# A change to a kernel

A Trainium2 kernel in raw Bass for eight cores. Each change is traced through the code before it is run; then its result is given, and at the end why.

## The inputs

From the reference program:

~~~python
D_MODEL = 1024
BATCH = 1
SEQ = 1024
DEPTH = 1
N_META = 16
BLOCK_Q = 128
HEAD_DIM = 64
N_HEADS_DIFF = 8
DIFF_V_DIM = 2 * HEAD_DIM
D_QK_DIFF = 2 * N_HEADS_DIFF * HEAD_DIM
D_DIFF = N_HEADS_DIFF * DIFF_V_DIM
N_HEADS_SB = 16
D_SB = N_HEADS_SB * HEAD_DIM
D_FF = 4 * D_MODEL
ROPE_THETA = 10000.0
EPS = 1e-6
IN_SIZES = [D_QK_DIFF, D_QK_DIFF, D_DIFF, D_SB, D_SB, D_SB, D_MODEL, D_MODEL]
D_IN = sum(IN_SIZES)
kernel_name = "hybrid_diffattn_stickbreaking_gated"
_drawn_inputs = setup_inputs
def setup_inputs(seed: int = 0) -> dict:
    key = jax.random.key(seed)
    ks = jax.random.split(key, 16)
    nrm = jax.random.normal
    f32 = jnp.float32
    return {
        "x": nrm(ks[0], (BATCH, SEQ, D_MODEL), f32),
        "meta_tokens": nrm(ks[1], (N_META, D_MODEL), f32),
        "norm_mix_g": 1.0 + 0.02 * nrm(ks[2], (DEPTH, D_MODEL), f32),
        "w_in": nrm(ks[3], (DEPTH, D_MODEL, D_IN), f32) * D_MODEL ** -0.5,
        "lambda_q1": 0.1 * nrm(ks[4], (DEPTH, HEAD_DIM), f32),
        "lambda_k1": 0.1 * nrm(ks[5], (DEPTH, HEAD_DIM), f32),
        "lambda_q2": 0.1 * nrm(ks[6], (DEPTH, HEAD_DIM), f32),
        "lambda_k2": 0.1 * nrm(ks[7], (DEPTH, HEAD_DIM), f32),
        "subln_g": 1.0 + 0.02 * nrm(ks[8], (DEPTH, DIFF_V_DIM), f32),
        "w_out_a": nrm(ks[9], (DEPTH, D_DIFF, D_MODEL), f32) * D_DIFF ** -0.5,
        "w_out_b": nrm(ks[10], (DEPTH, D_SB, D_MODEL), f32) * D_SB ** -0.5,
        "w_out": nrm(ks[11], (DEPTH, D_MODEL, D_MODEL), f32) * D_MODEL ** -0.5,
        "norm_mlp_g": 1.0 + 0.02 * nrm(ks[12], (DEPTH, D_MODEL), f32),
        "w_up": nrm(ks[13], (DEPTH, D_MODEL, D_FF), f32) * D_MODEL ** -0.5,
        "w_down": nrm(ks[14], (DEPTH, D_FF, D_MODEL), f32) * D_FF ** -0.5,
        "norm_final_g": 1.0 + 0.02 * nrm(ks[15], (D_MODEL,), f32),
    }
def setup_inputs(seed=0):
    import zlib
    import numpy as np
    out = dict(_drawn_inputs(seed))
    spreads = {}
    factors = {'norm_mix_g': 3.14,
     'lambda_k1': 4.285,
     'lambda_q2': 4.548,
     'subln_g': 18.262,
     'norm_mlp_g': 10.147,
     'norm_final_g': 22.929}
    for name, (base, spread) in spreads.items():
        noise = np.random.default_rng([zlib.crc32(name.encode()), seed]).standard_normal(out[name].shape)
        drawn = base * np.exp(spread * noise) if base else spread * noise
        out[name] = __import__('jax').numpy.asarray(drawn.astype(out[name].dtype))
    for name, factor in factors.items():
        out[name] = (out[name] * factor).astype(out[name].dtype)
    return out
~~~

## The kernel

This version passes the check below. Parts that the changes do not touch are left out, as marked.

~~~python
from contextlib import ExitStack
import itertools
import math
import numpy as np
import concourse.bass as bass
from concourse import mybir
F32 = mybir.dt.float32
F32R = mybir.dt.float32r
ALU = mybir.AluOpType
ACT = mybir.ActivationFunctionType
AXX = mybir.AxisListType.X
CORES = 8
P = 128
BANK = 512
D = 1024
KT = D // P
META = 16
SEQ = 1024
L = META + SEQ
ROWS = SEQ // CORES
HD = 64
# ... lines 22 to 29 left out
KEY_TILES = SEQ // P + 1
TILE_GROUP = 3
GROUPS = KEY_TILES // TILE_GROUP
# ... lines 33 to 37 left out
FIRST_GATE = UNITS * UNIT_SLOTS
N_SLOTS = FIRST_GATE + GATE_PRODUCTS * GATE_SLOTS
RAW, RING = 3, 4
GATE_RAW = RAW + 2
# ... lines 42 to 46 left out
P_Q, P_KA, P_KB, P_V, PRODUCTS = 0, 1, 4, 7, 16
WIDE = 4 * BANK
RAW2, RING2 = 8, 4
HEADS = ("A0", "A1", "B0", "B1")
SCORE_BUF = {"A0": 0, "A1": 1, "B0": 2, "B1": 1}
REST_BUF = {"B0": 3, "B1": 4}
TURN_BUF = {"A": 0, "B0": 2, "B1": 1}
# ... lines 54 to 58 left out
LAST_VALUES = 13
# ... lines 60 to 108 left out
        for kind, what, g in items:
            yield UNITS, (n, 1), kind, UNITS - 1, what, g
ITEMS = list(pe_items())
TURN_NO = {(w, x, g): n for n, (_, _, k, w, x, g) in enumerate([i for i in ITEMS if i[2] == "turn"])}
PROB_NO = {k: n for n, k in enumerate([k for k in TURN_NO if k[1] != "q"])}
VALUE_NO = {(w, x, g): n for n, (_, _, k, w, x, g) in enumerate([i for i in ITEMS if i[2] == "values"])}
# ... lines 115 to 119 left out
def words(ap):
    return ap.bitcast(F32)
class Scratch:
# ... lines 123 to 131 left out
    def sb(self, name, shape, dt=F32):
        return self.ctx.enter_context(self.nc.sbuf_tensor(name, shape, dt))
    def sem(self, name):
        self.used.append(self.nc.alloc_semaphore(name))
        return self.used[-1]
    def sems(self, name, n):
        return [self.sem(f"{name}{i}") for i in range(n)]
def stage_attend(nc, ps, a, hn_hi, hn_lo, outs, o_ssum, o_gain, cos, sin, ident, wide_raw, wide_loaded):
    with Scratch(nc) as s:
        hq_hi, hq_lo = s.sb("hq_hi", [P, KT, ROWS], F32R), s.sb("hq_lo", [P, KT, ROWS], F32R)
        w_raw = s.sb("w_raw", [P, RAW, SLOT])
        w_hi, w_lo = s.sb("w_hi", [P, RING, SLOT], F32R), s.sb("w_lo", [P, RING, SLOT], F32R)
# ... lines 144 to 152 stand in the diff
        o_part = s.sb("o_part", [P, 2, P])
        q_raw, q_sin = (o_part[:, i, :].rearrange("p (h c) -> p h c", h=2) for i in range(2))
        ones = s.sb("ones", [P, 1])
        mx, neg_max, z_sum = s.sb("mx", [P, 2]), s.sb("neg_max", [P, 2]), s.sb("z_sum", [P, 2])
        z_inv, z_coef = s.sb("z_inv", [P, 2]), s.sb("z_coef", [P, 1])
        n_ssum, n_rstd = s.sb("n_ssum", [P, KEY_TILES + 1]), s.sb("n_rstd", [P, KEY_TILES + 1])
        minus_half = s.sb("minus_half", [P, 1])
        lam_in = s.sb("lam_in", [P, 4, HD])
        lam_s, neg_lam = s.sb("lam_s", [P, 8]), s.sb("neg_lam", [P, 1])
        x_loaded, g_loaded, squared = s.sems("x_loaded", KEY_TILES + 1), s.sem("g_loaded"), s.sem("squared")
        mean_eps, rooted = s.sem("mean_eps"), s.sem("rooted")
        scaled, n_turned = s.sem("scaled"), s.sem("n_turned")
        n_hi_done, n_lo_done = s.sem("n_hi_done"), s.sem("n_lo_done")
        ident_zeroed, ident_made, zeroed = s.sem("ident_zeroed"), s.sem("ident_made"), s.sem("zeroed")
        tables, q_tables, lam_loaded = s.sem("tables"), s.sem("q_tables"), s.sem("lam_loaded")
        lam_step, lam_exp = s.sem("lam_step"), s.sem("lam_exp")
        w_loaded = s.sems("w_loaded", GATE_RAW)
        w_hi_done, w_lo_done, w_used = s.sem("w_hi_done"), s.sem("w_lo_done"), s.sem("w_used")
        q_done, ka_done, kb_done, v_done = s.sem("q_done"), s.sem("ka_done"), s.sem("kb_done"), s.sem("v_done")
        q_copied, ka_copied = s.sem("q_copied"), s.sem("ka_copied")
        q_step, q_roped = s.sem("q_step"), s.sem("q_roped")
        swapped = s.sems("swapped", 2)
        sin_done, cos_done, ka_added = s.sem("sin_done"), s.sem("cos_done"), s.sem("ka_added")
        ka_hi_done, ka_lo_done = s.sem("ka_hi_done"), s.sem("ka_lo_done")
        kb_hi_done, kb_lo_done = s.sem("kb_hi_done"), s.sem("kb_lo_done")
        v_hi_done, v_lo_done = s.sem("v_hi_done"), s.sem("v_lo_done")
        scored, masked, maxed, shifted = s.sem("scored"), s.sem("masked"), s.sem("maxed"), s.sem("shifted")
        exped, z_inverted, z_coefed, mixed = s.sem("exped"), s.sem("z_inverted"), s.sem("z_coefed"), s.sem("mixed")
# ... lines 181 to 186 stand in the diff
        norm_tiles = ["meta"] + list(range(SEQ // P)) + ["q"]
        x_bufs = [mask[:, 0:D], att[:, 0, 0:D], att[:, 1, 0:D], att[:, 2, 0:D], att[:, 3, 0:D], outs[:, 0, :], outs[:, 1, :],
                  cos[:, 0:D], sin[:, 0:D], att[:, 4, 0:D]]
        gain = rope[:, :, :].rearrange("p a c -> p (a c)")[:, 0:D]
        junk = s.sb("junk", [P, D])
        def norm_place(t):
            return (0, ROWS) if t == "q" else (0, META) if t == "meta" else (META + t * P, P)
        def normed(n, low, half):
# ... lines 195 to 197 left out
        def product_no(u, p):
            return PRODUCT_NO[u, p]
        def slot_no(u, i):
            return UNIT_SLOTS * u + (i if u else FIRST_SLOTS[i])
        def raw(n):
            at, before = (n % RAW, 0) if n < FIRST_GATE else ((n - FIRST_GATE) % GATE_RAW, FIRST_GATE)
            count = (n - before) // (GATE_RAW if before else RAW) + 1 + (before // RAW if at < RAW else 0)
            place = w_raw[:, at, :] if at < RAW else (rope[:, :, :].rearrange("p a c -> p (a c)"), mask)[at - RAW][:, 0:SLOT]
            return place, w_loaded[at], 16 * count
        def slot_used(n):
            if n >= FIRST_GATE:
                g, i = divmod(n - FIRST_GATE, GATE_SLOTS)
                return (gate_done, g + 1) if i == GATE_SLOTS - 1 else (w_used, 2 * UNITS + (GATE_SLOTS - 1) * g + i + 1)
            u, i = divmod(n, UNIT_SLOTS)
            if u == 0:
# ... lines 213 to 220 stand in the diff
            return w_lo[:, slot % RING, k * n:(k + 1) * n]
        with nc.Block() as block:
            @block.sync
            def _(sp):
# ... lines 225 to 277 left out
            def _(pe):
                def turn_tokens(n):
                    m = norm_place(norm_tiles[n])[1]
                    pe.wait_ge(scaled, n + 1)
                    for half in range(2):
                        if n >= 2:
                            pe.wait_ge(n_lo_done, 2 * (n - 2) + half + 1)
                        for x in range(4):
                            kt = half * 4 + x
                            mm = pe.transpose(ps[:, N_BANKS[n % 2][half], x * P:x * P + m],
                                              x_bufs[n][0:m, kt * P:(kt + 1) * P], ident[0:m, 0:m])
                        mm.then_inc(n_turned, 1)
                def wait_bank(u, p):
                    no = product_no(u, p) - 3
# ... lines 292 to 304 left out
                def queries(u, half):
# ... lines 306 to 308 left out
                    for k in range(4 * half, 4 * half + 4):
# ... lines 310 to 312 left out
                        mm = pe.matmul(out, x_hi, hi(slot, k % 4, 2 * P), start=False, stop=(k == KT - 1))
                    mm.then_inc(q_done if half else w_used, 1)
                def gate_slot(n):
# ... lines 316 to 320 left out
                    for j in range(2):
# ... lines 322 to 325 left out
                        mm = pe.matmul(out, x_hi, hi(slot, j, BANK), start=False, stop=(k == KT - 1))
                    mm.then_inc(gate_done if i == GATE_SLOTS - 1 else w_used, 1)
                def keys(u, b, c, half):
# ... lines 329 to 333 left out
                    for k in range(4 * half, 4 * half + 4):
# ... lines 335 to 337 left out
                        mm = pe.matmul(out, hi(slot, k, P), x_hi, start=False, stop=(k == KT - 1))
                    if half:
                        mm.then_inc((ka_done, kb_done)[b], 1)
                def values(u, t, half):
# ... lines 342 to 346 left out
                    for k in range(4 * half, 4 * half + 4):
# ... lines 348 to 350 left out
                        mm = pe.matmul(out, x_hi, hi(slot, k % 4, 2 * P), start=False, stop=(k == KT - 1))
# ... lines 352 to 370 left out
                def scores(u, head):
                    b, h = HEADS.index(head) // 2, HEADS.index(head) % 2
                    no = len(HEADS) * u + HEADS.index(head)
# ... lines 374 to 386 left out
                def turn(u, what, g):
                    no = TURN_NO[u, what, g]
                    if no:
                        pe.wait_ge(t_lo_done, no)
                    if what == "q":
                        pe.wait_ge(q_roped, u + 1)
                        for n in range(len(HEADS)):
                            mm = pe.transpose(ps[:, T_BANK, n * P:(n + 1) * P], q_twice[:, n, :, :].rearrange("p x c -> p (x c)"), ident[:, :])
                        mm.then_inc(turned, 1)
# ... lines 396 to 398 left out
                    elif g == 0:
                        pe.wait_ge(taken, 2 * u + (1 if what == "B0" else 2))
                    for x in range(TILE_GROUP):
                        k0 = key_col(g * TILE_GROUP + x)
                        mm = pe.transpose(ps[:, T_BANK, x * P:(x + 1) * P], att[:, TURN_BUF[what], k0:k0 + P], ident[:, :])
                    mm.then_inc(turned, 1)
                def weigh(u, what, g):
                    ring = PROB_NO[u, what, g] % 2
                    pe.wait_ge(t_lo_done, TURN_NO[u, what, g] + 1)
                    if what == "A":
                        pe.wait_ge(v_lo_done, KEY_TILES * u + TILE_GROUP * (g + 1))
# ... lines 410 to 425 stand in the diff
                turn_tokens(1)
                for t in range(KEY_TILES):
                    pe.wait_ge(n_lo_done, 2 * (t + 1))
                    part(0, P_V + t, 0)
                    part(0, P_V + t, 1)
# ... lines 431 to 435 left out
                for u in range(UNITS + 1):
                    for p, half in itertools.product(range(PRODUCTS if u else P_V), range(2)):
# ... lines 438 to 441 left out
                        while item is not None and item[:2] == (u, (p, half)):
                            _, _, kind, unit, what, g = item
# ... lines 444 to 451 left out
            def _(act):
# ... lines 453 to 486 left out
                def copy_keys(u, c):
# ... lines 488 to 493 left out
                    act.activation(rope[:, j % 2, 0:n], ps[:, product_no(u, P_KA + c) % 3, 0:n], ACT.Copy).then_inc(ka_copied, 1)
                def keys_a_high(u, c):
# ... lines 496 to 500 left out
                    act.activation(k_stack[0][1][HD:P, k0:k0 + n], rope[HD:P, j % 2, 0:n], ACT.Copy).then_inc(ka_hi_done, 1)
                def keys_b_high(u, c):
# ... lines 503 to 506 left out
                    bank = ps[:, product_no(u, P_KB + c) % 3, 0:n]
                    act.activation(k_stack[1][0][0:HD, k0:k0 + n], bank[0:HD, :], ACT.Copy)
                    act.activation(k_stack[1][1][HD:P, k0:k0 + n], bank[HD:P, :], ACT.Copy).then_inc(kb_hi_done, 1)
                def values_high(u, t):
                    m = META if t == 0 else P
                    act.wait_ge(v_done, KEY_TILES * u + t + 1)
                    if u:
# ... lines 514 to 520 stand in the diff
                    if what == "q":
                        if u:
                            act.wait_ge(scored, 3 * len(HEADS) * u)
                        act.activation(qt_hi[:, :], ps[:, T_BANK, :], ACT.Copy).then_inc(t_hi_done, 1)
                        return
# ... lines 526 to 532 stand in the diff
                                   accum_out=z_sum[:, h:h + 1]).then_inc(exped, 1)
                def sigmoids(u, head):
                    z, rest = SCORE_BUF[head], REST_BUF[head]
                    act.wait_ge(masked, 3 * (len(HEADS) * u + HEADS.index(head) + 1))
                    if head == "B1" and u:
                        act.wait_ge(taken, 2 * u)
# ... lines 539 to 551 stand in the diff
                    values_high(u, 5)
                    sigmoids(u, "B0")
                    values_high(u, 6)
                    turned_high(u, "A", 0)
                    values_high(u, 7)
                    turned_high(u, "A", 1)
                    sigmoids(u, "B1")
                    values_high(u, 8)
                def out_square(u):
                    act.wait_ge(o_summed, u + 1)
                    act.activation(o_part[:, 0, :], outs[:, 0, u * P:(u + 1) * P], ACT.Square, accum_out=o_ssum[:, u:u + 1]).then_inc(o_squared, 1)
# ... lines 563 to 607 left out
                turned_high(0, "A", 1)
                keys_a_high(1, 2)
                turned_high(0, "A", 2)
                keys_b_high(1, 1)
                turned_high(0, "B0", 0)
                keys_b_high(1, 2)
                turned_high(0, "B0", 1)
                split(slot_no(2, S_Q))
# ... lines 616 to 627 stand in the diff
                values_phase(1)
                for u in range(2, UNITS):
                    w, first = u - 1, UNIT_SLOTS * u
                    turned_high(w, "A", 2)
# ... lines 632 to 644 left out
                    split(first + UNIT_SLOTS)
                    keys_a_high(u, 1)
                    turned_high(w, "B1", 0)
# ... lines 648 to 653 stand in the diff
                    split(first + UNIT_SLOTS + 1)
# ... lines 655 to 660 stand in the diff
                    out_square(w)
                    values_phase(u)
                w, first = UNITS - 1, FIRST_GATE
                turned_high(w, "A", 2)
                split(first + 2)
                split(first + 3)
                for n in range(N_SLOTS - FIRST_GATE):
                    for kind, what, group in GATE_ITEMS.get(n, []):
# ... lines 669 to 676 stand in the diff
            @block.vector
            def _(dve):
                def scale(n):
                    m = norm_place(norm_tiles[n])[1]
                    dve.wait_ge(rooted, n + 1)
                    dve.scalar_tensor_tensor(out=x_bufs[n][0:m, :], in0=x_bufs[n][0:m, :], scalar=n_rstd[0:m, n:n + 1],
                                             in1=gain[0:m, :], op0=ALU.mult, op1=ALU.mult).then_inc(scaled, 1)
                def tokens_low(n):
                    m = norm_place(norm_tiles[n])[1]
                    for half in range(2):
                        dve.wait_ge(n_hi_done, 2 * n + half + 1)
                        dve.tensor_tensor(normed(n, 1, half),
                                          ps[:, N_BANKS[n % 2][half], :].rearrange("p (k c) -> p k c", c=P)[:, :, 0:m],
                                          normed(n, 0, half), ALU.subtract).then_inc(n_lo_done, 1)
                def split(n):
# ... lines 692 to 694 left out
                    dve.tensor_tensor(w_lo[:, n % RING, :], raw(n)[0], w_hi[:, n % RING, :], ALU.subtract).then_inc(w_lo_done, 1)
# ... lines 696 to 699 left out
                def add_sin(u, c):
# ... lines 701 to 703 left out
                    dve.tensor_tensor(rope[:, j % 2, 0:n], rope[:, j % 2, 0:n], rope[:, 2 + j % 2, 0:n], ALU.add).then_inc(ka_added, 1)
                def stack_low(b, src, k0, n):
                    for h in range(2):
                        own, other = slice(h * HD, (h + 1) * HD), slice((1 - h) * HD, (2 - h) * HD)
                        stack = k_stack[b][h]
                        last = dve.tensor_tensor(stack[other, k0:k0 + n], src[own, :], stack[own, k0:k0 + n], ALU.subtract)
# ... lines 710 to 714 left out
                def keys_b_low(u, c):
                    j, (k0, n) = 3 * u + c, K_CHUNKS[c]
                    dve.wait_ge(kb_hi_done, j + 1)
                    stack_low(1, ps[:, product_no(u, P_KB + c) % 3, 0:n], k0, n).then_inc(kb_lo_done, 1)
# ... lines 719 to 725 stand in the diff
                    if what == "q":
# ... lines 727 to 733 stand in the diff
                    if u and head == "A1":
                        dve.wait_ge(turned, TURN_NO[u - 1, "B1", GROUPS - 1] + 1)
                    if u and head == "A0":
                        dve.wait_ge(taken, 2 * u)
                    if u and head == "B0":
                        dve.wait_ge(turned, TURN_NO[u - 1, "B0", GROUPS - 1] + 1)
                    if head == "B1":
                        dve.wait_ge(mixed, u + 1)
                    for c, (k0, n) in enumerate(K_CHUNKS):
                        dve.wait_ge(scored, 3 * no + c + 1)
                        dve.scalar_tensor_tensor(out=att[:, buf, k0:k0 + n], in0=ps[:, S_BANKS[c], 0:n], scalar=SCALE,
                                                 in1=mask[:, strict + k0:strict + k0 + n], op0=ALU.mult, op1=ALU.add).then_inc(masked, 1)
                def row_max(u, h):
                    dve.wait_ge(masked, 3 * (len(HEADS) * u + h + 1))
                    dve.reduce_max(mx[:, h:h + 1], att[:, h, :], AXX).then_inc(maxed, 1)
                    dve.wait_ge(maxed, 2 * u + h + 1)
                    dve.tensor_scalar(neg_max[:, h:h + 1], mx[:, h:h + 1], -1.0, None, ALU.mult).then_inc(shifted, 1)
                def mix(u):
                    dve.wait_ge(exped, 2 * u + 2)
                    dve.reciprocal(z_inv[:, :], z_sum[:, :]).then_inc(z_inverted, 1)
                    dve.wait_ge(z_inverted, u + 1)
                    dve.tensor_scalar(z_coef[:, :], z_inv[:, 1:2], z_sum[:, 0:1], neg_lam[:, 0:1], ALU.mult, ALU.mult).then_inc(z_coefed, 1)
                    dve.wait_ge(z_coefed, u + 1)
                    dve.scalar_tensor_tensor(out=att[:, 0, :], in0=att[:, 1, :], scalar=z_coef[:, 0:1], in1=att[:, 0, :],
                                             op0=ALU.mult, op1=ALU.add).then_inc(mixed, 1)
                def scan(u, head):
                    no = 2 * u + (0 if head == "B0" else 1)
                    dve.wait_ge(split_b, 2 * no + 2)
                    r = att[:, REST_BUF[head], :][:, ::-1]
# ... lines 763 to 772 stand in the diff
                    values_low(u, 2)
                    values_low(u, 3)
# ... lines 775 to 781 left out
                    turned_low(u, "A", 0)
                    values_low(u, 7)
# ... lines 784 to 790 stand in the diff
                    scale(n)
                    if n:
# ... lines 793 to 798 left out
                for t in (KEY_TILES - 2, KEY_TILES - 1):
# ... lines 800 to 803 left out
                for n in range(2):
                    dve.tensor_tensor(lam_in[:, 2 * n, :], lam_in[:, 2 * n, :], lam_in[:, 2 * n + 1, :], ALU.mult).then_inc(lam_step, 1)
                    dve.wait_ge(lam_step, 2 * n + 1)
                    dve.reduce_sum(lam_s[:, n:n + 1], lam_in[:, 2 * n, :], AXX).then_inc(lam_step, 1)
                dve.wait_ge(lam_exp, 1)
                dve.tensor_scalar(lam_s[:, 4:5], lam_s[:, 2:3], LAM_INIT, None, ALU.add).then_inc(lam_step, 1)
# ... lines 810 to 854 left out
                turned_low(0, "A", 2)
# ... lines 856 to 859 left out
                keys_b_low(1, 2)
                turned_low(0, "B0", 1)
# ... lines 862 to 875 stand in the diff
                    turned_low(w, "A", 2)
                    split(first + S_KA)
# ... lines 878 to 892 left out
                    keys_a_low(u, 1)
                    turned_low(w, "B1", 0)
# ... lines 895 to 901 stand in the diff
                    split(first + UNIT_SLOTS + 1)
                    add_mask(u, "A0")
# ... lines 904 to 924 stand in the diff
                    m = norm_place(norm_tiles[n])[1]
                    pool.wait_ge(squared, n + 1)
                    pool.tensor_scalar(n_ssum[0:m, n:n + 1], n_ssum[0:m, n:n + 1], 1.0 / D, EPS, ALU.mult, ALU.add).then_inc(mean_eps, 1)
                    pool.wait_ge(mean_eps, n + 1)
                    pool.tensor_tensor(n_rstd[0:m, n:n + 1], n_ssum[0:m, n:n + 1], minus_half[0:m, :], ALU.pow).then_inc(rooted, 1)
                def rotate_queries(u):
# ... lines 931 to 933 left out
                    pool.tensor_tensor(q_twice[:, 0:2, 0, :], q_raw, cos_q[:, :].unsqueeze(1).broadcast_to([P, 2, HD]), ALU.mult).then_inc(q_step, 1)
                    for x in range(2):
                        pool.tensor_tensor(t2[:, :, x, :], q2[:, :, 1 - x, :], s2[:, x, :].unsqueeze(1).broadcast_to([P, 2, HD // 2]),
                                           ALU.mult).then_inc(q_step, 1)
                    pool.wait_ge(q_step, 3 * u + 3)
                    pool.tensor_tensor(q_twice[:, 0:2, 1, :], q_twice[:, 0:2, 0, :], q_sin, ALU.add)
                    pool.tensor_tensor(q_twice[:, 0:2, 0, :], q_twice[:, 0:2, 0, :], q_sin, ALU.add).then_inc(q_roped, 1)
# ... lines 941 to 975 left out
def stage_finish(nc, ps, a, outs, o_ssum, o_gain, gates, ident, wide_raw, w_loaded, out, stored):
    FC = D_FF // BANK
    def halves(x, g):
# ... lines 979 to 985 stand in the diff
    for f in range(1, FC):
        steps += halves("up", f) if f > 1 else []
        steps += [("half", "dn", f - 1, 0)] + turn_of("r", f) + [("half", "dn", f - 1, 1)]
    steps += halves("dn", FC - 1)
    turn_no = {t[1:3]: n for n, t in enumerate([t for t in steps if t[0] == "turn"])}
    using = [t[1:] for t in steps if t[0] == "half"]
    slot_of = {t: n for n, t in enumerate(using)}
    product_no = {t[:2]: n for n, t in enumerate([t for t in using if t[0] != "dn" and t[2] == 0])}
    N = len(using)
    ROWS_OF = {"ub": "ob", "ua": "oa", "wo": "m", "up": "hm"}
    T_BANKS, D_BANKS = (4, 5), (6, 7)
    with Scratch(nc) as s:
        w_hi, w_lo = s.sb("f_hi", [P, RING2, WIDE], F32R), s.sb("f_lo", [P, RING2, WIDE], F32R)
        x_rows, gain, last_gain = s.sb("f_x", [P, D]), s.sb("f_gain", [P, D]), s.sb("f_last_gain", [P, D])
        o_mean, o_root, o_rstd = s.sb("f_o_mean", [P, UNITS]), s.sb("f_o_root", [P, UNITS]), s.sb("f_o_rstd", [P, UNITS])
        merged = s.sb("f_merged", [P, D])
        y = merged
        ssum, rstd = s.sb("f_ssum", [P, 2]), s.sb("f_rstd", [P, 2])
        relu, r = s.sb("f_relu", [P, 2, BANK]), s.sb("f_r", [P, 2, BANK])
        gated = r[:, 0, :]
        wide = {x: [s.sb(f"f_{x}t{i}", [P, n * P], F32R) for i in range(2)] for x, n in (("oa", KT), ("ob", KT), ("r", KT))}
        wide["m"], wide["hm"] = wide["ob"], wide["oa"]
        w_hi_done, w_lo_done, w_used = s.sem("f_w_hi_done"), s.sem("f_w_lo_done"), s.sem("f_w_used")
# ... lines 1009 to 1020 stand in the diff
                return []
            first = at
            while steps[first][0] == "turn":
                first -= 1
            return [slot_of[steps[first][1:]] + RING2]
        for x, g, i in using:
            last = x != "dn" and i == 1
            count += not last
            slot_used.append((done, product_no[x, g] + 1) if last else (w_used, count))
# ... lines 1030 to 1035 left out
        def turned_rows(x, g, i):
            c = g % 2 * BANK
            return wide[x][i][:, c:c + BANK]
        with nc.Block() as block:
            @block.sync
            def _(sp):
# ... lines 1042 to 1055 left out
            def _(pe):
                def turn(x, g):
                    no = turn_no[x, g]
# ... lines 1059 to 1066 left out
                    elif x == "r":
                        pe.wait_ge(emptied, product_no["up", g] + 1)
                    src = r[:, g % 2, :] if x == "r" else source[x][:, g * BANK:(g + 1) * BANK]
                    for i in range(4):
                        mm = pe.transpose(ps[:, T_BANKS[no % 2], i * P:(i + 1) * P], src[:, i * P:(i + 1) * P], ident[:, :])
                    mm.then_inc(turned, 1)
                def half(x, g, i):
                    slot = slot_of[x, g, i]
                    ring = slot % RING2
                    if x == "dn":
                        bank, rows, tiles = ps[:, D_BANKS[i], :], "r", g
                        first, last = g == 0, g == FC - 1
                    else:
                        bank, rows, tiles = ps[:, product_no[x, g] % 4, :], ROWS_OF[x], i
# ... lines 1081 to 1087 stand in the diff
                    pe.wait_ge(*split_done(slot))
                    x_hi, x_lo = turned_rows(rows, tiles, 0), turned_rows(rows, tiles, 1)
                    for k in range(4):
                        kc, wc = slice(k * P, (k + 1) * P), slice(k * BANK, (k + 1) * BANK)
                        pe.matmul(bank, x_hi[:, kc], w_lo[:, ring, wc], start=(first and k == 0), stop=False)
                        pe.matmul(bank, x_lo[:, kc], w_hi[:, ring, wc], start=False, stop=False)
                        mm = pe.matmul(bank, x_hi[:, kc], w_hi[:, ring, wc], start=False, stop=(last and k == 3))
                    mm.then_inc(slot_used[slot][0], 1)
# ... lines 1096 to 1101 left out
            def _(act):
# ... lines 1103 to 1109 left out
                def high(x, g):
                    no, dst = turn_no[x, g], turned_rows(x, g, 0)
                    act.wait_ge(turned, no + 1)
                    if x == "m":
                        act.wait_ge(done, product_no["ub", 1] + 1)
                    if x == "hm":
                        act.wait_ge(done, product_no["ua", 1] + 1)
                    if x == "r" and g >= 2:
                        act.wait_ge(*slot_used[slot_of["dn", g - 2, 1]])
                    if x == "oa":
                        act.activation(dst, ps[:, T_BANKS[no % 2], :], ACT.Copy, scale=o_gain[:, 0:1]).then_inc(hi_done, 1)
                    else:
                        act.activation(dst, ps[:, T_BANKS[no % 2], :], ACT.Copy).then_inc(hi_done, 1)
                def row_norm(n):
                    act.wait_ge(added, 2 * n + 2)
                    junk = ps[:, 6 - 6 * n:8 - 6 * n, :].rearrange("p b c -> p (b c)")
                    if n:
                        act.wait_ge(emptied, len(product_no))
                    act.activation(junk, x_rows[:, :], ACT.Square, accum_out=ssum[:, n:n + 1]).then_inc(squared, 1)
                    act.wait_ge(meaned, n + 1)
                    act.activation(rstd[:, n:n + 1], ssum[:, n:n + 1], ACT.Sqrt).then_inc(rooted, 1)
                def rectify(f):
                    no = product_no["up", f]
                    act.wait_ge(done, no + 1)
# ... lines 1134 to 1149 stand in the diff
                        high(x, g)
                    elif x == "up" and i == 1:
                        rectify(g)
                    for n in splits_behind(at):
# ... lines 1154 to 1156 left out
            def _(dve):
                def split(n):
# ... lines 1159 to 1161 left out
                    dve.tensor_tensor(low_part(n), wide_raw(n), high_part(n), ALU.subtract).then_inc(w_lo_done, 1)
                def low(x, g):
                    no, dst, hi = turn_no[x, g], turned_rows(x, g, 1), turned_rows(x, g, 0)
                    dve.wait_ge(hi_done, no + 1)
                    if x == "oa":
                        dve.scalar_tensor_tensor(out=dst, in0=ps[:, T_BANKS[no % 2], :], scalar=o_gain[:, 0:1], in1=hi,
                                                 op0=ALU.mult, op1=ALU.subtract).then_inc(lo_done, 1)
                    else:
                        dve.tensor_tensor(dst, ps[:, T_BANKS[no % 2], :], hi, ALU.subtract).then_inc(lo_done, 1)
                def empty(x, g):
                    no = product_no[x, g]
# ... lines 1173 to 1182 left out
                    elif x == "wo":
                        if g == 0:
                            dve.wait_ge(x_loaded, 16)
                        dve.tensor_tensor(x_rows[:, c], bank, x_rows[:, c], ALU.add).then_inc(emptied, 1)
                        dve.wait_ge(emptied, no + 1)
                        dve.sem_inc(added, 1)
                    else:
# ... lines 1190 to 1192 left out
                        dve.scalar_tensor_tensor(out=r[:, g % 2, :], in0=bank, scalar=0.0, in1=relu[:, g % 2, :],
                                                 op0=ALU.max, op1=ALU.mult).then_inc(emptied, 1)
                def row_rstd(n):
                    dve.wait_ge(squared, n + 1)
                    dve.tensor_scalar(ssum[:, n:n + 1], ssum[:, n:n + 1], 1.0 / D, EPS, ALU.mult, ALU.add).then_inc(meaned, 1)
                    dve.wait_ge(rooted, n + 1)
                    dve.reciprocal(rstd[:, n:n + 1], rstd[:, n:n + 1]).then_inc(inverted, 1)
                    dve.wait_ge(inverted, n + 1)
                def row_scale(n, row_gain, c):
# ... lines 1202 to 1209 stand in the diff
                dve.wait_ge(o_inverted, 1)
                oa = outs[:, 0, :].rearrange("p (h c) -> p h c", c=P)
                dve.tensor_tensor(oa, oa, o_rstd[:, :].unsqueeze(2).broadcast_to([P, UNITS, P]), ALU.mult).then_inc(o_normed, 1)
# ... lines 1213 to 1220 stand in the diff
                            row_rstd(0)
                            row_scale(0, gain, slice(0, D))
                        low(x, g)
                    elif x != "dn" and i == 1:
                        empty(x, g)
                    for n in splits_behind(at):
                        split(n)
                for half in range(2):
# ... lines 1229 to 1231 left out
                    dve.tensor_tensor(x_rows[:, c], ps[:, D_BANKS[half], :], x_rows[:, c], ALU.add).then_inc(added, 1)
# ... lines 1233 to 1235 left out
def build(nc, a, out):
    with ExitStack() as keep:
        ps = keep.enter_context(nc.psum_tensor("banks", [P, 8, BANK], F32))
        ident = keep.enter_context(nc.sbuf_tensor("ident", [P, P], F32))
# ... lines 1240 to 1242 left out
        outs = keep.enter_context(nc.sbuf_tensor("outs", [P, 2, D], F32))
# ... lines 1244 to 1262 left out
        both = w[:, :, [qa, qb], u].reshape(2, 4, P, 2 * P)
        slots += [both[i].transpose(1, 0, 2).reshape(P, SLOT) for i in range(2)]
        slots += [w[:, :, k, u].transpose(1, 0, 2).reshape(P, SLOT) for k in (ka, kb)]
        both = w[:, :, [va, vb], u].reshape(2, 4, P, 2 * P)
# ... lines 1267 to 1313 left out
~~~

## The check

Each version is built for the chip and then run in the instruction-level simulator with its race detector on. The run must end, and the outputs must be finite and agree with the reference within bounds. A version can fail by a data race, a semaphore race, a deadlock, NaN or inf, wrong values, a read of memory that it has not written, or a refusal by the build. The simulator fills memory that was never written with NaN and refuses most reads of bytes that still belong to an earlier tile.

## Change 1, to the kernel above

~~~diff
--- before.py
+++ after.py
@@ -144,9 +144,9 @@
         k_stack = [[s.sb(f"k_stack{b}{h}", [P, L], F32R) for h in range(2)] for b in range(2)]
         rope = s.sb("rope", [P, 4, K_CHUNKS[0][1]])
         mask = s.sb("mask", [P, L + 1])
-        v = s.sb("v", [P, KEY_TILES, 2, 2, P], F32R)
+        v = s.sb("v", [P, KEY_TILES, 4, 2, HD], F32R)
         att = s.sb("att", [P, 5, L])
-        at_hi, at_lo = s.sb("at_hi", [P, 2, TILE_GROUP * P], F32R), s.sb("at_lo", [P, 2, TILE_GROUP * P], F32R)
+        at = s.sb("at", [P, 2, 2, TILE_GROUP * P], F32R)
         q_twice = s.sb("q_twice", [P, 4, 2, HD])
         cos_q, sin_q = s.sb("cos_q", [P, HD]), s.sb("sin_q", [P, HD])
         qt_hi, qt_lo = s.sb("qt_hi", [P, 4 * P], F32R), s.sb("qt_lo", [P, 4 * P], F32R)
@@ -181,6 +181,7 @@
         split_b, scanned, taken = s.sem("split_b"), s.sem("scanned"), s.sem("taken")
         turned, t_hi_done, t_lo_done = s.sem("turned"), s.sem("t_hi_done"), s.sem("t_lo_done")
         valued, o_parted, o_summed, o_squared = s.sem("valued"), s.sem("o_parted"), s.sem("o_summed"), s.sem("o_squared")
+        b_folded, b_shifted, b_summed = s.sem("b_folded"), s.sem("b_shifted"), s.sem("b_summed")
         gate_done, gate_copied = s.sem("gate_done"), s.sem("gate_copied")
         S_BANKS, T_BANK, O_BANK = (4, 5, 6), 3, 7
         N_BANKS = ((6, 7), (4, 5))
@@ -213,8 +214,10 @@
                 i = FIRST_ORDER[i]
             return {S_Q: (w_used, 2 * u + 1 if u else 2), S_Q + 1: (q_done, u + 1), S_KA: (ka_done, 3 * u + 3), S_KB: (kb_done, 3 * u + 3),
                     S_V: (w_used, 2 * u + 2 if u else 1), S_V + 1: (v_done, KEY_TILES * (u + 1))}[i]
-        def b_sums(x):
-            return ps[:, O_BANK, 2 * P:4 * P].rearrange("p (h x c) -> p h x c", h=2, x=2)[:, :, x, :]
+        def head_a(x):
+            return ps[:, O_BANK, 0:2 * P].rearrange("p (h x c) -> p h x c", h=2, x=2)[:, :, x, :]
+        def fold_place(h):
+            return junk[:, (2 * h) * P:(2 * h + 1) * P], junk[0:HD, (2 * h + 1) * P:(2 * h + 2) * P]
         def hi(slot, k, n):
             return w_hi[:, slot % RING, k * n:(k + 1) * n]
         def lo(slot, k, n):
@@ -410,16 +413,18 @@
                     if what == "A" and g == 0:
                         if u:
                             pe.wait_ge(o_summed, u)
+                    if what != "A" and g == 0 and (u or what == "B1"):
+                        pe.wait_ge(b_folded, 2 * u + int(what[1]))
                     for x in range(TILE_GROUP):
-                        t = g * TILE_GROUP + x
+                        t, q = g * TILE_GROUP + x, slice(x * P, (x + 1) * P)
                         if what == "A":
-                            out, val = ps[:, O_BANK, 0:2 * P], v[:, t, 0, :, :].rearrange("p x c -> p (x c)")
+                            out, val = ps[:, O_BANK, 0:2 * P], v[:, t, 0:2, :, :].rearrange("p h x c -> p (h x c)")
+                            pe.matmul(out, at[:, ring, 1, q], val, start=(t == 0), stop=False)
+                            mm = pe.matmul(out, at[:, ring, 0, q], val, start=False, stop=(t == KEY_TILES - 1))
                         else:
-                            h = int(what[1])
-                            out = ps[:, O_BANK, (2 + h) * P:(3 + h) * P].rearrange("p (x c) -> p x c", c=HD)
-                            val = v[:, t, 1, :, h * HD:(h + 1) * HD]
-                        pe.matmul(out, at_lo[:, ring, x * P:(x + 1) * P], val, start=(t == 0), stop=False)
-                        mm = pe.matmul(out, at_hi[:, ring, x * P:(x + 1) * P], val, start=False, stop=(t == KEY_TILES - 1))
+                            out = ps[:, O_BANK, 2 * P:4 * P].rearrange("p (x c) -> p x c", x=2)
+                            val = v[:, t, 2 + int(what[1]), :, :].rearrange("p x c -> p (x c)")
+                            mm = pe.matmul(out, val, at[:, ring, :, q], start=(t == 0), stop=(t == KEY_TILES - 1))
                     mm.then_inc(valued, 1)
                 pe.wait_ge(ident_made, 1)
                 turn_tokens(0)
@@ -514,7 +519,7 @@
                         act.wait_ge(valued, 3 * GROUPS * u - GROUPS + 1 + t // TILE_GROUP)
                     else:
                         act.wait_ge(zeroed, 3)
-                    act.activation(v[0:m, t, :, 0, :], ps[0:m, product_no(u, P_V + t) % 3, 0:2 * P].rearrange("p (b c) -> p b c", c=P),
+                    act.activation(v[0:m, t, :, 0, :], ps[0:m, product_no(u, P_V + t) % 3, 0:2 * P].rearrange("p (b c) -> p b c", c=HD),
                                    ACT.Copy).then_inc(v_hi_done, 1)
                 def turned_high(u, what, g):
                     act.wait_ge(turned, TURN_NO[u, what, g] + 1)
@@ -526,7 +531,7 @@
                     no = PROB_NO[u, what, g]
                     if no >= 2:
                         act.wait_ge(valued, no - 1)
-                    act.activation(at_hi[:, no % 2, :], ps[:, T_BANK, 0:TILE_GROUP * P], ACT.Copy).then_inc(t_hi_done, 1)
+                    act.activation(at[:, no % 2, 0, :], ps[:, T_BANK, 0:TILE_GROUP * P], ACT.Copy).then_inc(t_hi_done, 1)
                 def exp(u, h):
                     act.wait_ge(shifted, 2 * u + h + 1)
                     act.activation(att[:, h, :], att[:, h, :], ACT.Exp, bias=neg_max[:, h:h + 1],
@@ -539,13 +544,18 @@
                     act.activation(att[:, rest, :], att[:, z, :], ACT.Sigmoid, scale=-1.0).then_inc(split_b, 1)
                     act.wait_ge(split_b, 4 * u + (1 if head == "B0" else 3))
                     act.activation(att[:, z, :], att[:, z, :], ACT.Sigmoid).then_inc(split_b, 1)
+                def shift_b(u, h):
+                    whole, low = fold_place(h)
+                    act.wait_ge(b_folded, 2 * u + h + 1)
+                    if u:
+                        act.wait_ge(b_summed, 2 * (u - 1) + h + 1)
+                    act.activation(low, whole[HD:P, :], ACT.Copy).then_inc(b_shifted, 1)
                 def out_part(u):
-                    act.wait_ge(valued, 3 * GROUPS * (u + 1))
+                    act.wait_ge(valued, VALUE_NO[u, "A", GROUPS - 1] + 1)
                     act.wait_ge(q_roped, min(u + 2, UNITS))
                     if u:
                         act.wait_ge(o_summed, u)
-                    act.activation(o_part[:, 0, :], ps[:, O_BANK, P:2 * P], ACT.Copy, scale=z_inv[:, 0:1])
-                    act.activation(o_part[:, 1, :].rearrange("p (h c) -> p h c", c=HD), b_sums(1), ACT.Copy).then_inc(o_parted, 1)
+                    act.activation(o_part[:, 0, :].rearrange("p (h c) -> p h c", c=HD), head_a(1), ACT.Copy, scale=z_inv[:, 0:1]).then_inc(o_parted, 1)
                 def values_phase(u):
                     exp(u, 1)
                     values_high(u, 4)
@@ -616,12 +626,14 @@
                 turned_high(0, "B0", 2)
                 turned_high(0, "B1", 0)
                 turned_high(0, "B1", 1)
+                shift_b(0, 0)
                 values_high(1, 0)
                 values_high(1, 1)
                 turned_high(0, "B1", 2)
                 split(slot_no(2, S_Q + 1))
                 values_high(1, 2)
                 out_part(0)
+                shift_b(0, 1)
                 exp(1, 0)
                 values_high(1, 3)
                 out_square(0)
@@ -648,6 +660,7 @@
                     keys_b_high(u, 0)
                     keys_a_high(u, 2)
                     keys_b_high(u, 1)
+                    shift_b(w, 0)
                     turned_high(w, "B1", 1)
                     keys_b_high(u, 2)
                     turned_high(w, "B1", 2)
@@ -655,6 +668,7 @@
                     values_high(u, 0)
                     values_high(u, 1)
                     out_part(w)
+                    shift_b(w, 1)
                     exp(u, 0)
                     values_high(u, 2)
                     values_high(u, 3)
@@ -669,8 +683,12 @@
                         if kind == "turn":
                             turned_high(w, what, group)
                     split(first + n + RING)
+                    if n == 8:
+                        shift_b(w, 0)
                     if n == LAST_VALUES:
                         out_part(w)
+                    if n == LAST_VALUES + 1:
+                        shift_b(w, 1)
                     if n % GATE_SLOTS == GATE_SLOTS - 1:
                         open_gates(n // GATE_SLOTS)
                 out_square(w)
@@ -719,7 +737,7 @@
                 def values_low(u, t):
                     m = META if t == 0 else P
                     dve.wait_ge(v_hi_done, KEY_TILES * u + t + 1)
-                    dve.tensor_tensor(v[0:m, t, :, 1, :], ps[0:m, product_no(u, P_V + t) % 3, 0:2 * P].rearrange("p (b c) -> p b c", c=P),
+                    dve.tensor_tensor(v[0:m, t, :, 1, :], ps[0:m, product_no(u, P_V + t) % 3, 0:2 * P].rearrange("p (b c) -> p b c", c=HD),
                                       v[0:m, t, :, 0, :], ALU.subtract).then_inc(v_lo_done, 1)
                 def turned_low(u, what, g):
                     dve.wait_ge(t_hi_done, TURN_NO[u, what, g] + 1)
@@ -727,7 +745,7 @@
                         dve.tensor_tensor(qt_lo[:, :], ps[:, T_BANK, :], qt_hi[:, :], ALU.subtract).then_inc(t_lo_done, 1)
                         return
                     ring = PROB_NO[u, what, g] % 2
-                    dve.tensor_tensor(at_lo[:, ring, :], ps[:, T_BANK, 0:TILE_GROUP * P], at_hi[:, ring, :], ALU.subtract).then_inc(t_lo_done, 1)
+                    dve.tensor_tensor(at[:, ring, 1, :], ps[:, T_BANK, 0:TILE_GROUP * P], at[:, ring, 0, :], ALU.subtract).then_inc(t_lo_done, 1)
                 def add_mask(u, head):
                     no, strict = len(HEADS) * u + HEADS.index(head), int(head[0] == "B")
                     buf = SCORE_BUF[head]
@@ -763,10 +781,19 @@
                     dve.tensor_tensor_scan(r, r, ones[:, 0:1].broadcast_to([P, L]), 1.0, ALU.mult, ALU.mult).then_inc(scanned, 1)
                 def out_sum(u):
                     dve.wait_ge(o_parted, u + 1)
-                    dve.scalar_tensor_tensor(out=outs[:, 0, u * P:(u + 1) * P], in0=ps[:, O_BANK, 0:P], scalar=z_inv[:, 0:1], in1=o_part[:, 0, :],
-                                             op0=ALU.mult, op1=ALU.add)
-                    dve.tensor_tensor(outs[:, 1, u * P:(u + 1) * P].rearrange("p (h c) -> p h c", c=HD), b_sums(0),
-                                      o_part[:, 1, :].rearrange("p (h c) -> p h c", c=HD), ALU.add).then_inc(o_summed, 1)
+                    dve.scalar_tensor_tensor(out=outs[:, 0, u * P:(u + 1) * P].rearrange("p (h c) -> p h c", c=HD), in0=head_a(0), scalar=z_inv[:, 0:1],
+                                             in1=o_part[:, 0, :].rearrange("p (h c) -> p h c", c=HD), op0=ALU.mult, op1=ALU.add).then_inc(o_summed, 1)
+                def fold_b(u, h):
+                    whole, _ = fold_place(h)
+                    dve.wait_ge(valued, VALUE_NO[u, f"B{h}", GROUPS - 1] + 1)
+                    if u:
+                        dve.wait_ge(b_shifted, 2 * (u - 1) + h + 1)
+                        dve.wait_ge(b_summed, 2 * (u - 1) + h + 1)
+                    dve.tensor_reduce(whole, ps[:, O_BANK, 2 * P:4 * P].rearrange("p (x c) -> p c x", x=2), AXX, ALU.add).then_inc(b_folded, 1)
+                def sum_b(u, h):
+                    whole, low = fold_place(h)
+                    dve.wait_ge(b_shifted, 2 * u + h + 1)
+                    dve.tensor_tensor(outs[h * HD:(h + 1) * HD, 1, u * P:(u + 1) * P], whole[0:HD, :], low, ALU.add).then_inc(b_summed, 1)
                 def values_phase(u):
                     add_mask(u, "A1")
                     row_max(u, 1)
@@ -784,7 +811,7 @@
                     turned_low(u, "A", 1)
                     values_low(u, 8)
                 dve.memset(ones[:, :], 1.0).then_inc(zeroed, 1)
-                dve.memset(words(v[:, 0, :, :, :].rearrange("p b x c -> p (b x c)")), 0.0).then_inc(zeroed, 1)
+                dve.memset(words(v[:, 0, :, :, :].rearrange("p h x c -> p (h x c)")), 0.0).then_inc(zeroed, 1)
                 dve.memset(minus_half[:, :], -0.5).then_inc(zeroed, 1)
                 dve.wait_ge(g_loaded, 16)
                 for n in range(len(norm_tiles)):
@@ -862,14 +889,18 @@
                 split(slot_no(2, S_Q))
                 turned_low(0, "B0", 2)
                 turned_low(0, "B1", 0)
+                fold_b(0, 0)
                 turned_low(0, "B1", 1)
                 values_low(1, 0)
+                sum_b(0, 0)
                 add_mask(1, "A0")
                 turned_low(0, "B1", 2)
                 values_low(1, 1)
                 row_max(1, 0)
                 split(slot_no(2, S_Q + 1))
+                fold_b(0, 1)
                 out_sum(0)
+                sum_b(0, 1)
                 values_phase(1)
                 for u in range(2, UNITS):
                     w, first = u - 1, UNIT_SLOTS * u
@@ -895,7 +926,9 @@
                     add_sin(u, 2)
                     keys_b_low(u, 0)
                     keys_a_low(u, 2)
+                    fold_b(w, 0)
                     keys_b_low(u, 1)
+                    sum_b(w, 0)
                     turned_low(w, "B1", 1)
                     keys_b_low(u, 2)
                     turned_low(w, "B1", 2)
@@ -904,21 +937,30 @@
                     row_max(u, 0)
                     values_low(u, 0)
                     values_low(u, 1)
+                    fold_b(w, 1)
                     out_sum(w)
+                    sum_b(w, 1)
                     values_phase(u)
                 w, first = UNITS - 1, FIRST_GATE
                 turned_low(w, "A", 2)
                 split(first + 2)
                 split(first + 3)
                 for n in range(N_SLOTS - FIRST_GATE):
+                    if n == 7:
+                        fold_b(w, 0)
                     for kind, what, group in GATE_ITEMS.get(n, []):
                         if kind == "turn":
                             turned_low(w, what, group)
                     if n == 0:
                         scan(w, "B1")
                     split(first + n + RING)
+                    if n == 8:
+                        sum_b(w, 0)
                     if n == LAST_VALUES:
+                        fold_b(w, 1)
                         out_sum(w)
+                    if n == LAST_VALUES + 1:
+                        sum_b(w, 1)
             @block.gpsimd
             def _(pool):
                 def rstd(n):
@@ -979,7 +1021,7 @@
         return [("half", x, g, 0), ("half", x, g, 1)]
     def turn_of(x, g):
         return [("turn", x, g, 0)]
-    steps = turn_of("ob", 0) + turn_of("ob", 1) + halves("ub", 0) + turn_of("oa", 0) + turn_of("oa", 1) + halves("ub", 1) + halves("ua", 0)
+    steps = halves("ub", 0) + turn_of("oa", 0) + turn_of("oa", 1) + halves("ub", 1) + halves("ua", 0)
     steps += [("half", "ua", 1, 0)] + turn_of("m", 0) + [("half", "ua", 1, 1), ("half", "wo", 0, 0), ("half", "wo", 1, 0)] + turn_of("m", 1)
     steps += [("half", "wo", 0, 1), ("half", "wo", 1, 1)] + turn_of("hm", 0) + turn_of("hm", 1) + halves("up", 0)
     steps += [("half", "up", 1, 0)] + turn_of("r", 0) + [("half", "up", 1, 1)]
@@ -1009,12 +1051,13 @@
         x_loaded, gains_loaded = s.sem("f_x_loaded"), s.sem("f_gains_loaded")
         o_meaned, o_rooted, o_inverted = s.sem("f_o_meaned"), s.sem("f_o_rooted"), s.sem("f_o_inverted")
         o_normed = s.sem("f_o_normed")
+        ob_hi_done, ob_lo_done = s.sem("f_ob_hi_done"), s.sem("f_ob_lo_done")
         turned, hi_done, lo_done = s.sem("f_turned"), s.sem("f_hi_done"), s.sem("f_lo_done")
         done, emptied = s.sem("f_done"), s.sem("f_emptied")
         merged_done, added, relued = s.sem("f_merged_done"), s.sem("f_added"), s.sem("f_relued")
         squared, meaned, rooted, inverted, normed = (s.sem("f_squared"), s.sem("f_meaned"), s.sem("f_rooted"),
                                                      s.sem("f_inverted"), s.sem("f_normed"))
-        source = {"oa": outs[:, 0, :], "ob": outs[:, 1, :], "m": merged[:, :], "hm": y[:, :]}
+        source = {"oa": outs[:, 0, :], "m": merged[:, :], "hm": y[:, :]}
         slot_used, count = [], 0
         def splits_behind(at):
             if at + 1 < len(steps) and steps[at + 1][0] == "turn":
@@ -1081,7 +1124,9 @@
                         first, last = i == 0, i == 1
                         if first and product_no[x, g] >= 4:
                             pe.wait_ge(emptied, product_no[x, g] - 3)
-                    if g == 0 or x == "dn":
+                    if x == "ub" and g == 0:
+                        pe.wait_ge(ob_lo_done, tiles + 1)
+                    elif g == 0 or x == "dn":
                         pe.wait_ge(lo_done, turn_no[rows, tiles] + 1)
                     if slot == slot_of["dn", 0, 0]:
                         pe.wait_ge(squared, 1)
@@ -1134,16 +1179,16 @@
                     if f >= 2:
                         act.wait_ge(emptied, no - 1)
                     act.activation(relu[:, f % 2, :], ps[:, no % 4, :], ACT.Relu).then_inc(relued, 1)
+                def ob_high(g):
+                    act.activation(turned_rows("ob", g, 0), outs[:, 1, g * BANK:(g + 1) * BANK], ACT.Copy).then_inc(ob_hi_done, 1)
                 for g in range(2):
-                    high("ob", g)
+                    ob_high(g)
                     split(g)
                 act.wait_ge(o_meaned, 1)
                 act.activation(o_root[:, :], o_mean[:, :], ACT.Sqrt).then_inc(o_rooted, 1)
                 for n in range(2, RING2):
                     split(n)
                 for at, (kind, x, g, i) in enumerate(steps):
-                    if x == "ob":
-                        continue
                     if kind == "turn":
                         if x == "hm" and g == 0:
                             row_norm(0)
@@ -1202,8 +1247,12 @@
                     dve.scalar_tensor_tensor(out=y[:, c], in0=x_rows[:, c], scalar=rstd[:, n:n + 1], in1=row_gain[:, c],
                                              op0=ALU.mult, op1=ALU.mult).then_inc(normed, 1)
                 dve.tensor_scalar(o_mean[:, :], o_ssum[:, :], 1.0 / P, EPS, ALU.mult, ALU.add).then_inc(o_meaned, 1)
+                def ob_low(g):
+                    dve.wait_ge(ob_hi_done, g + 1)
+                    dve.tensor_tensor(turned_rows("ob", g, 1), outs[:, 1, g * BANK:(g + 1) * BANK], turned_rows("ob", g, 0),
+                                      ALU.subtract).then_inc(ob_lo_done, 1)
                 for g in range(2):
-                    low("ob", g)
+                    ob_low(g)
                     split(g)
                 dve.wait_ge(o_rooted, 1)
                 dve.reciprocal(o_rstd[:, :], o_root[:, :]).then_inc(o_inverted, 1)
@@ -1213,8 +1262,6 @@
                 for n in range(2, RING2):
                     split(n)
                 for at, (kind, x, g, i) in enumerate(steps):
-                    if x == "ob":
-                        continue
                     if kind == "turn":
                         if x == "hm" and g == 0:
                             dve.wait_ge(gains_loaded, 32)
~~~

### Trace

1. The hunks in order.
 - `v` becomes `[P, KEY_TILES, 4, 2, HD]`, and `at_hi`/`at_lo` become `at [P, 2, 2, 384]`. Bytes are unchanged.
 - Semaphores `b_folded`, `b_shifted` and `b_summed` are new.
 - `b_sums` gives way to `head_a` (O_BANK columns 0:256) and `fold_place` (pieces of `junk`).
 - `weigh`: the B heads now use the values as stationary operand, write O_BANK columns 256:512, and wait on `b_folded`.
 - `values_high`, `values_low`, `turned_high` and `turned_low` are re-indexed.
 - ACT gains `shift_b`. `out_part` waits for less and reads only head A.
 - DVE gains `fold_b` and `sum_b`; `out_sum` keeps only head A. Calls are placed in the prologue, the loop and the tail.
 - The finish stage drops the `ob` turns and adds `ob_high`, `ob_low` and their two semaphores.

2. Value layout. A values product has 256 columns: 128 for A, then 64 for each B head. With `c=HD` these become blocks 0 to 3. A reads `v[:, t, 0:2, :, :]` as (h x c), 256 columns, and `head_a(x)` picks `x` with the same split. B reads block `2 + h`, 128 columns (x c). The meta tile is zeroed over the whole new shape by the memset. The layout agrees at every reader.

3. B product. `pe.matmul(out, val, at[:, ring, :, q], ...)` has stationary [128 keys, 128] and moving [128, 2, 128]. Its output is [128 (x c), 2, 128 queries], 256 fp32 in one bank. Partitions 0-63 carry v-high and 64-127 v-low; the two column blocks carry the high and low probabilities. `fold_b` adds the blocks, `shift_b` moves partitions 64-127 to 0-63, and `sum_b` adds them into `outs[h*64:(h+1)*64, 1, u*128:...]`. `fold_b` has one PSUM input; `sum_b` has two SBUF inputs, both starting at partition 0. The result is right and the operands are legal.

4. Accumulation bits. B0 and B1 now share columns 256:512, and each opens with `start=(t == 0)`. The Trainium skill's PSUM page says that such a matmul clears the bits of the whole bank and leaves the data. Are the groups run one after another? `valued` counts A as 1-3, B0 as 4-6 and B1 as 7-9 for u=0, the numbers the `v` reuse waits also assume. A is complete before B0 starts, so its data survives.

5. Does B1 overwrite B0 before the fold? B1 of u=0 waits `b_folded >= 1`; B0 of u=1 waits 2; B1 of u=1 waits 3. `fold_b(0,0)` gives 1 and `fold_b(0,1)` gives 2. A of u=1 waits `o_summed >= 1`, raised by `out_sum(0)` behind `fold_b(0,1)` on DVE. These bytes are guarded.

6. Fold buffers. `fold_b(1,0)` waits `b_shifted >= 1` and `b_summed >= 1`; `shift_b(1,0)` waits `b_summed >= 1`. `sum_b` waits `b_shifted`, which follows `b_folded`, so its same-engine read of `whole` is ordered too. For h=0 the columns are 0:128 and 128:256; for h=1, 256:384 and 384:512. Nothing overlaps.

7. Waits across engines. For u=0 DVE runs `fold_b(0,0)` after `turned_low(0,"B1",0)` and before `turned_low(0,"B1",1)`. It needs `valued >= 6`. `turned_high(0,"B1",1)` has PROB number 7 and itself waits `valued >= 6`, so B0's last group does not need B1 group 1. In the loop the fold sits at the same point. The left-out PE item list fixes the rest; no printed line closes a cycle. In the tail the fold comes before slot 7's items, whose list is left out.

8. Finish stage. `outs[:, 1, :]` holds features on partitions and unit u's queries at `u*128`, which is what `x_hi[:, kc]` needs. `ub` with g=0 waits `ob_lo_done >= i + 1`, raised after `ob_hi_done`. Turn numbers fall by two on all engines together because `ob` leaves `steps`. `steps[0]` is a half, so the backward search in `splits_behind` stops. `high("m")` still waits for `ub` 1 before overwriting `wide["ob"]`. No fault here.

9. Now `out_part`. The old wait was `valued >= 3 * GROUPS * (u + 1)`, 9 for u=0. The new one is `VALUE_NO[u, "A", GROUPS - 1] + 1`, 3 for u=0. It reads `head_a(1)` in O_BANK, all 128 partitions. Can PE be writing that bank meanwhile? Before it on ACT, `turned_high(0,"B1",2)` waits `valued >= 7` and `values_high(1,2)` waits `valued >= 7` as well as `v_done`. Neither wait on `valued` reaches 9. Whether `v_done` implies 9 depends on left-out PE positions. At n=13 in the tail the same relaxed wait stands, and B1's last values need `t_lo_done`, which comes only after ACT's own `turned_high(w,"B1",2)`.

10. A second pair does not depend on the PE list. `fold_b(0,1)` on DVE reads O_BANK columns 256:512 after `valued >= 9`. `out_part(0)` on ACT reads O_BANK columns 0:256 after `valued >= 3` and `q_roped`. `fold_b(0,1)` precedes `out_sum(0)`, so `o_parted` does not stand in front of it. `shift_b(0,1)`, which waits for that fold, comes after `out_part(0)`. `b_shifted >= 1` comes from before `out_part`. Nothing orders the two reads. The same holds for every later u.

11. Is that harmful, the columns being disjoint? The Trainium skill's PSUM page says any two engines on one bank and quadrant at once collide, reads against reads included, and disjoint columns do not help. The old `out_part` to `out_sum` chain serialized ACT and DVE there through `o_parted`; `fold_b(u,1)` escapes it. By bytes alone nothing conflicts, so a detector that looked only at overlapping bytes would let it through.

12. Weighing. Arithmetic, layout, fold buffers and the finish stage hold. The weak place is O_BANK around `out_part(u)`: an ACT read unordered with DVE's `fold_b(u,1)`, and possibly with PE's B1 writes. First met at u=0. The forecast is a PSUM bank conflict; the remaining doubt is whether the detector judges by bank or by bytes.

Verdict before the run: it fails with a data race (chance of passing: 42 in 100).

### Result

The version failed with a data race.

~~~text
PsumBankConflict: PSUM bank conflict (core 0): Activation READ(banks) and the earlier DVE READ(banks) both use PSUM bank 7, partitions 0-31, and nothing orders them: the earlier instruction is DVE instruction #141 and engine Activation is only synchronized with DVE instructions through #136.
Prior Instruction I-6438 : DVE TensorReduce wait:S[valued]>=9 out=[dt.float32@junk_set+256:[[1024, 128], [1, 128]]] in=[dt.float32@banks_set+3840:[[4096, 128], [1, 128], [128, 2]]] op=AluOpType.add axis=AxisListType.X  update:S[b_folded]++1
Current Instruction I-5203 : ACT Activation wait:S[q_roped]>=2 out=[dt.float32@o_part_set:[[256, 128], [1, 128]]] in=[dt.float32@banks_set+3648:[[4096, 128], [128, 2], [1, 64]], 0, dt.float32@z_inv_set:[[2, 128], [1, 1]], 0] func=ActivationFunctionType.Copy  update:S[o_parted]++1
~~~

## Trying a fix

Step 10 found this pair: the DVE TensorReduce I-6438 is `fold_b(0, 1)` (`valued>=9`, `b_folded`), and the ACT I-5203 is `out_part(0)` (`q_roped>=2`, `o_parted`), both in bank 7. `out_part(u)` must wait for `b_folded` at `2 * u + 2`, which also covers PE's B1 writes.

~~~diff
--- before.py
+++ after.py
@@ -553,4 +553,5 @@
                 def out_part(u):
                     act.wait_ge(valued, VALUE_NO[u, "A", GROUPS - 1] + 1)
+                    act.wait_ge(b_folded, 2 * u + 2)
                     act.wait_ge(q_roped, min(u + 2, UNITS))
                     if u:
~~~

Each `out_part(u)` now follows `fold_b(u, 1)`, itself behind the unit's last `valued`, and `out_sum(u)` still follows through `o_parted`. The prologue, loop and tail share the function. The new risk is a cycle: DVE reaches the fold after `row_max(u + 1, 0)`, which printed lines do not tie to `out_part(u)`. The left-out PE positions, and a second fault in `junk` or the finish stage, remain the doubts. Chance of passing: 77 in 100.

The patched version passed the check.

The pass confirms that the order closes the reported conflict and makes no deadlock; the patched version was not run on a chip. It cures the fault. `out_part(u)` can no longer run beside B1's weighing, an overlap that the same bank rule forbids, and the kept `valued` wait is now redundant. The forecast's "DVE reaches the fold after `row_max(u + 1, 0)`" is false in the tail, where no such call exists. Its doubts rested on left-out lines.

## Why change 1 failed

The deciding rule is in the Trainium skill's PSUM page: two different engines on one bank and quadrant at once collide, reads included, disjoint columns or not. In the kernel before the change, DVE's reads of the value products in O_BANK, in `out_sum`, waited for `o_parted`. On a chip an actual overlap raises `PSUM_COLLISION` and can return wrong data; whether this schedule really overlaps there was not tried on a chip.

The trace in hindsight. Steps 10 and 11 decided it, and they hold. Step 7 says "no printed line closes a cycle. In the tail the fold comes before slot 7's items", offered only as open because it rested on left-out lines; the patched version's pass settles that no deadlock lies there. Step 12's doubt whether the detector "judges by bank or by bytes" is settled: by bank and partitions. Step 9's possible overlap with PE's B1 writes rested on the left-out item list. The message does not name it, and the patched version excludes it, because `b_folded >= 2 * u + 2` implies `valued >= 9` at u=0.

To carry over. When a change adds an engine's access to a PSUM bank or weakens a wait on that bank, check that every two accesses by different engines to the same bank and quadrant are ordered, including two reads of disjoint columns.
